# A change to a kernel

A Trainium2 kernel in Tile. Each change is traced through the code before it is run; then its result is given, and at the end why.

## The inputs

From the reference program:

~~~python
D_MODEL = 1024
BATCH = 1
SEQ = 128
DEPTH = 2
DEC_BATCH = 1
DEC_SEQ = 512
PAST_LEN = 128
GRID_W = 64
N_MIXERS = 2
N_A_LAYERS = (DEPTH + 1) // 2
N_B_LAYERS = DEPTH // 2
EXPAND = 2
E_WIDTH = EXPAND * D_MODEL
CHUNK_A = 128
G_A = 8
H_B = 8
D_K = 128
D_V = E_WIDTH // H_B
KW = H_B * D_K
VW = H_B * D_V
CONV_K = 5
CHUNK_B = 64
B_IN_WIDTH = 2 * KW + 2 * VW + 4 * H_B
DEEPNORM_ALPHA = (2.0 * DEPTH) ** 0.25
DEEPNORM_BETA = (8.0 * DEPTH) ** -0.25
LN_EPS = 1e-6
POS_BASE = 10000.0
kernel_name = "hybrid_gmlp_deltanet_diffusion_step"
_first_inputs = setup_inputs
_narrow_inputs = setup_inputs
~~~

The reference program's inputs, by name, type and shape:

~~~text
x_prompt: float32 [1, 128, 1024]
x_sample: float32 [1, 512, 1024]
state_delta: float32 [1, 1, 2, 8, 128, 256]
c: float32 [1, 1024]
c_ctx: float32 [1024]
w_ada: float32 [2, 1024, 3072]
b_ada: float32 [2, 3072]
ln_g: float32 [2, 1024]
ln_b: float32 [2, 1024]
a_w_in: float32 [1, 1024, 6144]
a_ln_g: float32 [1, 2048]
a_ln_b: float32 [1, 2048]
a_w_s: float32 [1, 8, 128, 128]
a_b_s: float32 [1, 8, 128]
a_w_out: float32 [1, 2048, 1024]
b_w_in: float32 [1, 1024, 6176]
b_conv_w: float32 [1, 5, 4096]
b_A_log: float32 [1, 2, 8]
b_dt_bias: float32 [1, 2, 8]
b_norm_g: float32 [1, 256]
b_w_out: float32 [1, 2048, 1024]
~~~

## The kernel

This version passes the check below. Parts that the changes do not touch are left out, as marked.

~~~python
import math
import concourse.bass as bass
import concourse.tile as tile
from concourse import mybir
F32 = mybir.dt.float32
F32R = mybir.dt.float32r
F16 = mybir.dt.float16
AF = mybir.ActivationFunctionType
ALU = mybir.AluOpType
PSUM = bass.MemoryType.PSUM
P = 128
D = 1024
E = 2048
KC = D // P
EC = E // P
NPR = 128
NSA = 512
NT = NPR + NSA
TT = NT // P
HALF = NT // 2
H = 8
DV = 256
CONV = 5
PADN = NT + 2
LN_EPS = 1e-6
ALPHA = (2.0 * 2) ** 0.25
GA = 0.7978845608028654
GB = 0.044715
LV = 7
NPP, NPT, NPX, NPS = 2, 3, 1, 2
# ... lines 31 to 36 stand in the diff
    return ap.bitcast(F32)
def two(ap):
    return ap.rearrange("p (a b) -> p a b", a=2)
# ... lines 40 to 52 stand in the diff
        self.lo_engines = lo_engines
        self.items, self.raw, self.parts, self.size, self.at = [], [], [], [], 0
    def add(self, ap, split=True):
        self.items.append((ap, split))
    def take(self, n=1):
        k, nc = self.k, self.k.nc
        last = min(self.at + self.raws, len(self.items))
        while len(self.raw) < last:
            ap, split = self.items[len(self.raw)]
            size = 1
            for d in ap.shape[1:]:
                size *= d
            w = k.t(self.pool, [P, D], F32, "wraw", bufs=self.raws)
            dst = w[:, 0:size]
            if len(ap.shape) == 3:
                dst = dst.rearrange("p (a b) -> p a b", a=ap.shape[1])
            nc.sync.dma_start(dst, ap)
            self.raw.append(w)
            self.size.append(size)
            self.parts.append(None)
        last = min(self.at + self.his, len(self.raw))
        for i in range(self.at, last):
            if self.items[i][1] and self.parts[i] is None:
                hl = [k.t(self.pool, [P, D], F32R, x, bufs=self.his) for x in ("whi", "wlo")]
                eng = self.lo_engines[i % len(self.lo_engines)]
                m = self.size[i]
                k.split(hl[0][:, 0:m], hl[1][:, 0:m], self.raw[i][:, 0:m], eng)
                self.parts[i] = hl
        out = [self.parts[i] or self.raw[i] for i in range(self.at, self.at + n)]
        self.at += n
        return out[0] if n == 1 else out
class Trunk:
# ... lines 85 to 88 left out
    def name(self, s):
        self.n += 1
        return f"{s}_{self.n}"
    def t(self, pool, shape, dt, tag, bufs=None):
        kw = {} if bufs is None else {"bufs": bufs}
        return pool.tile(shape, dt, tag=tag, name=self.name(tag), **kw)
    def pool(self, name, bufs=1, **kw):
        return self.tc.tile_pool(name=name, bufs=bufs, reuse_waits="tile", **kw)
    def dram(self, shape, name):
        return self.tc.dram_tile(shape, F32, name=self.name(name))
    def split(self, hi, lo, src, e_lo=None):
        self.nc.scalar.copy(hi, src)
        (e_lo or self.nc.vector).tensor_tensor(lo, src, f32(hi), op=ALU.subtract)
    def mm3(self, out, l_hi, l_lo, r_hi, r_lo, start, stop):
        mm = self.nc.tensor.matmul
        mm(out, l_hi, r_hi, start=start, stop=False)
        mm(out, l_lo, r_hi, start=False, stop=False)
        mm(out, l_hi, r_lo, start=False, stop=stop)
    def transpose(self, out, src, ident):
        self.nc.tensor.transpose(out, src, ident)
    def rstd(self, sp, var, eps, n=1):
        nc = self.nc
        ve = self.t(sp, [P, n], F32, f"ve{n}")
        nc.vector.tensor_scalar(ve, var, eps, None, op0=ALU.add)
        r = self.t(sp, [P, n], F32, f"rs{n}")
        nc.gpsimd.tensor_tensor(r, ve, self.mhalf[:, 0:n], op=ALU.pow)
        return r
    def gelu2(self, sp, dst, u, n):
        nc, t = self.nc, self.t
        sq = t(sp, [P, n], F32, f"gsq{n}")
        v = two(sq) if n == NT else sq
# ... lines 120 to 122 left out
        nc.scalar.activation(sq, sq, AF.Tanh, scale=GA)
        nc.vector.scalar_tensor_tensor(dst, v, 1.0, u, op0=ALU.add, op1=ALU.mult)
    def constants(self, cp, keep):
        nc, a, t = self.nc, self.a, self.t
        load = nc.sync.dma_start
        self.cT = t(cp, [P, KC, 2], F32, "cT")
        load(self.cT, a["cT"])
        self.sel2 = t(cp, [P, 2], F32, "sel2")
        load(self.sel2, a["sel2"])
        b_adaT = t(cp, [P, 2, KC, 2], F32, "badaT")
        load(b_adaT, a["b_adaT"])
        self.posr = t(cp, [P, 4, 8], F32, "posr")
        load(self.posr, a["posr"])
        self.posc = t(cp, [P, 4, 64], F32, "posc")
        load(self.posc, a["posc"])
# ... lines 138 to 140 left out
        nc.scalar.activation(th, self.cT, AF.Tanh, scale=0.5)
# ... lines 142 to 149 left out
    def late_constants(self, cp):
        nc, a, t = self.nc, self.a, self.t
        self.ident = t(cp, [P, P], F32, "ident")
        nc.sync.dma_start(self.ident, a["ident"])
        self.gate_d = [self.dram([2, D], "gate") for _ in range(2)]
        self.n1 = [self.dram([P, D], "n1") for _ in range(TT)]
    def mod_block(self, sp, pp):
        nc, t = self.nc, self.t
        ps = t(pp, [P, 512], F32, "pmod")
        wa = self.ws.take(2)
        for i in range(2):
            w = wa[i].rearrange("p (k n) -> p k n", k=4)
            for j in range(4):
                nc.tensor.matmul(ps[32 * j : 32 * j + 32, 0:256], self.sil[:, 4 * i + j, :], w[:, j, :],
                                 start=(i == 0), stop=(i == 1), tile_position=(0, 32 * j))
        m = t(sp, [P, 256], F32, "modsb")
        nc.scalar.copy(m, ps[:, 0:256])
        return m
    def mod_shift_scale(self, sp, pp, layer, kc):
        nc = self.nc
        m = self.mod_block(sp, pp)
        pt = self.t(pp, [P, 512], F32, "pmod")
# ... lines 172 to 176 left out
    def mod_gate(self, sp, pp, layer, blk):
        nc, t = self.nc, self.t
        m = self.mod_block(sp, pp)
        pg = t(pp, [P, 512], F32, "pmod")
        nc.tensor.matmul(pg[0:2, 0:256], self.sel2, m, start=True, stop=True)
        g = t(sp, [2, 256], F32, "grow")
        cols = slice(blk * 256, (blk + 1) * 256)
# ... lines 184 to 199 left out
        for c, sl in ((0, slice(0, NPR)), (1, slice(NPR, NT))):
# ... lines 201 to 203 left out
    def layer_a(self, py):
        tc, nc, a, t, pool = self.tc, self.nc, self.a, self.t, self.pool
        y = t(py, [P, EC, NT], F32, "y")
        with pool("a_v") as pv, pool("a_c") as pc:
            vh = t(pv, [P, TT, E], F32, "vh")
# ... lines 209 to 212 left out
            with (pool("a_pv", 5, space=PSUM) as ppv, pool("a_pm", 2, space=PSUM) as ppm,
# ... lines 214 to 217 left out
                for blk in range(4):
                    pt = [t(ppv, [P, 512], F32, "pacc") for _ in range(TT)]
                    for kc in range(KC):
# ... lines 221 to 224 left out
                        for i in range(TT):
                            sl = slice(i * P, (i + 1) * P)
# ... lines 227 to 237 left out
                    for i in range(TT):
                        dst = vh[:, i, blk * 512 : (blk + 1) * 512]
# ... lines 240 to 261 left out
            with (pool("a_pu", 2, space=PSUM) as ppu, pool("a_px", 1, space=PSUM) as ppx,
                  pool("a_pn", 2, space=PSUM) as ppm, pool("a_su", 2) as ps_):
                adas = [(0, KC + b) for b in range(4)] + [(1, b) for b in range(KC + 4)]
                for c in range(EC):
                    px = t(ppx, [P, 2 * 512], F32, "pmix")
                    pu = [t(ppu, [P, 2, 512], F32, "puz") for _ in range(2)]
                    for s in range(2):
                        w_hi, w_lo = (w.rearrange("p (k n) -> p k n", k=KC) for w in self.ws.take())
                        for n in range(2):
                            for kc in range(KC):
                                sl = slice(n * HALF, (n + 1) * HALF)
# ... lines 273 to 285 left out
                    nc.vector.scalar_tensor_tensor(
                        mx.rearrange("p (a b) -> p a b", a=TT), px[:, 0:NT].rearrange("p (a b) -> p a b", a=TT),
                        glnT[:, c : c + 1], bmap[:, c, None, :].broadcast_to([P, TT, P]), op0=ALU.mult, op1=ALU.add)
# ... lines 289 to 295 left out
    def out_phase(self, layer, get_y, finish):
        nc, a, t, pool = self.nc, self.a, self.t, self.pool
        with (pool("o_pa", 5, space=PSUM) as ppa, pool("o_pt", 3, space=PSUM) as pp,
              pool("o_y", 6) as psy, pool("o_s", 2) as ps_, pool("o_r", 1) as pr):
            rt = [t(pr, [P, D], F32, f"r{i}") for i in range(TT)]
            gates = [t(pr, [P, 2, 512], F32, f"gate{hf}") for hf in range(2)]
# ... lines 302 to 304 left out
            for hf in range(2):
                for c in range(2):
                    nc.sync.dma_start(gates[hf][:, c, :], self.gate_d[layer][c : c + 1, hf * 512 : (hf + 1) * 512]
                                      .broadcast_to([P, 512]))
                pt = [t(ppa, [P, 512], F32, "pacc") for _ in range(TT)]
                def mms(i, kc, ys, w):
                    sl = slice(i * P, (i + 1) * P)
                    self.mm3(pt[i], ys[0][:, sl], ys[1][:, sl], w[0][:, kc % 2, :], w[1][:, kc % 2, :],
# ... lines 313 to 319 left out
                def get(kc):
                    hi = t(psy, [P, NT], F32R, "yhi")
                    lo = t(psy, [P, NT], F32R, "ylo")
                    get_y(kc, hi, lo)
                    return hi, lo
                tail = 0 if hf == 0 else 4
                for kc in range(EC - tail):
                    if kc % 2 == 0:
                        w = [x.rearrange("p (k n) -> p k n", k=2) for x in self.ws.take()]
                    ys = get(kc)
                    for i in range(TT):
                        mms(i, kc, ys, w)
                if tail:
                    w2 = [[x.rearrange("p (k n) -> p k n", k=2) for x in b] for b in self.ws.take(2)]
                    yy = [get(kc) for kc in range(EC - tail, EC)]
                for i in range(TT):
# ... lines 336 to 338 left out
                    if hf == 1:
                        mv = t(ps_, [P, 2], F32, "omv")
                        nc.vector.bn_aggr(mv, stats[:, i])
                        r = self.rstd(ps_, mv[:, 1:2], LN_EPS)
# ... lines 343 to 345 left out
                        nc.scalar.activation(n, rt[i], AF.Identity, scale=r, bias=nm)
                        finish(i, n, pp, ps_)
# ... lines 348 to 359 left out
    def ln_rows(self, pool, layer, tag):
        nc, t = self.nc, self.t
        r = t(pool, [P, 2, D], F32, tag)
        nc.sync.dma_start(r, self.a["ln"][layer : layer + 1].broadcast_to([P, 2, D]))
        return r
    def out_a(self, y):
        nc, a, t = self.nc, self.a, self.t
        def get_y(kc, hi, lo):
            self.split(hi, lo, y[:, kc, :])
# ... lines 369 to 373 left out
        nc.vector.tensor_tensor(gs, st[:, :, 1, :], lnT[:, 0, :, None].broadcast_to([P, KC, 2]), op=ALU.mult)
        nc.vector.tensor_tensor(bs, st[:, :, 1, :], lnT[:, 1, :, None].broadcast_to([P, KC, 2]), op=ALU.mult)
        nc.vector.tensor_tensor(bs, bs, st[:, :, 0, :], op=ALU.add)
        def finish(i, n, pp, sp):
# ... lines 378 to 380 left out
            for q in range(2):
                pt = t(pp, [P, 4, P], F32, "ptr")
                for j in range(4):
                    kc = 4 * q + j
                    self.transpose(pt[:, j, :], n[:, kc * P : (kc + 1) * P], self.ident)
                for j in range(4):
                    kc = 4 * q + j
                    nc.scalar.activation(h[:, kc, :], pt[:, j, :], AF.Identity, scale=gs[:, kc, c : c + 1],
                                         bias=bs[:, kc, c : c + 1])
            sl = slice(i * P, (i + 1) * P)
            self.split(self.hT_hi[:, :, sl], self.hT_lo[:, :, sl], h)
        self.out_phase(0, get_y, finish)
    def layer_b(self):
        tc, nc, a, t, pool = self.tc, self.nc, self.a, self.t, self.pool
        self.ws.lo_engines = [nc.gpsimd]
        self.y_d = [self.dram([P, NT], "yd") for _ in range(EC)]
        self.e_d = [self.dram([P, H, P], "ed") for _ in range(TT)]
        self.kv_d = [self.dram([P, TT, P + DV], "kvd") for _ in range(H)]
        with (pool("b_pp", NPP, space=PSUM) as self.pp, pool("b_pt", NPT, space=PSUM) as self.pt,
              pool("b_px", NPX, space=PSUM) as self.px, pool("b_ps", NPS, space=PSUM) as self.psS, pool("b_c") as bc):
            self.masks = t(bc, [P, 4, P], F32, "masks")
            nc.sync.dma_start(self.masks, a["masks"])
            self.wm = t(bc, [P, LV + 1, 2, P], F16, "wm")
            nc.sync.dma_start(self.wm, a["wm"])
            self.id16 = t(bc, [P, P], F16, "id16")
            nc.scalar.copy(self.id16, self.ident)
            self.convw = t(bc, [P, H, 4, CONV], F32, "convw")
            nc.sync.dma_start(self.convw, a["convw"])
            self.ngT = t(bc, [P, 2], F32, "ngT")
            nc.sync.dma_start(self.ngT, a["ngT"])
            nc.vector.tensor_scalar(self.ngT, self.ngT, 0.5, None, op0=ALU.mult)
            self.scal = t(bc, [P, 6, TT, H], F32, "scal")
            self.neg = t(bc, [P, 2, TT, H], F32, "neg")
            self.beta = t(bc, [P, TT, 2, H], F32, "beta")
            with pool("b_g", 1) as bg, pool("b_g2", 2) as bg2:
                self.gates_b(bg, bg2)
            with pool("b_1", 1) as self.b1, pool("b_2", 2) as self.b2:
                self.xp = [t(self.b1, [P, NT + 6], F32, f"xp{i}") for i in range(2)]
# ... lines 419 to 431 stand in the diff
        w_hi, w_lo = (x[:, 0:256].rearrange("p (k n) -> p k n", k=KC) for x in w)
        abT = t(sp, [32, NT], F32, "abT")
        for n in range(2):
            ps = t(self.pp, [P, 512], F32, "pp")
            for kc in range(KC):
                sl = slice(n * HALF, (n + 1) * HALF)
                self.mm3(ps[0:32, 0:HALF], w_hi[:, kc, :], w_lo[:, kc, :], self.hT_hi[:, kc, sl],
                         self.hT_lo[:, kc, sl], kc == 0, kc == KC - 1)
            nc.scalar.copy(abT[:, n * HALF : (n + 1) * HALF], ps[0:32, 0:HALF])
        pa = t(self.pt, [P, TT, 2, 2 * H], F32, "pt")
        for c in range(TT):
            self.transpose(pa[:, c], abT[:, c * P : (c + 1) * P], self.ident[0:32, 0:32])
        rows = t(sp, [P, 2, 2 * H], F32, "abrow")
        nc.sync.dma_start(rows, a["arow"].broadcast_to([P, 2, 2 * H]))
        bcast = lambda r: r[:, None, :].broadcast_to([P, TT, 2 * H])
        shape = [P, TT, 2 * H]
        x = t(sp, shape, F32, "gx")
        nc.vector.tensor_tensor(x, pa[:, :, 0, :], bcast(rows[:, 1]), op=ALU.add)
        bt = self.beta.rearrange("p c d h -> p c (d h)")
        nc.scalar.activation(bt, pa[:, :, 1, :], AF.Tanh, scale=0.5)
        nc.vector.tensor_scalar(bt, bt, 0.5, 0.5, op0=ALU.mult, op1=ALU.add)
        ax = t(sp, shape, F32, "gax")
        nc.vector.scalar_tensor_tensor(ax, x, -1.0, x, op0=ALU.mult, op1=ALU.max)
        e = t(sp, shape, F32, "ge")
        nc.scalar.activation(e, ax, AF.Exp, scale=-1.0)
        d = t(sp, shape, F32, "gd")
# ... lines 458 to 460 left out
        s2 = t(sp, shape, F32, "gs2")
        nc.vector.tensor_tensor(s2, e, e, op=ALU.mult)
        acc = t(sp, shape, F32, "gacc")
        nc.vector.tensor_scalar(acc, s2, 2.0 / 15.0, 2.0 / 13.0, op0=ALU.mult, op1=ALU.add)
        for k in (11, 9, 7, 5, 3, 1):
            nc.vector.tensor_tensor(acc, acc, s2, op=ALU.mult)
            nc.vector.tensor_scalar(acc, acc, 2.0 / k, None, op0=ALU.add)
        nc.vector.tensor_tensor(acc, acc, e, op=ALU.mult)
        nc.vector.scalar_tensor_tensor(acc, x, 0.0, acc, op0=ALU.max, op1=ALU.add)
        ea = t(sp, [P, 2 * H], F32, "gea")
        nc.scalar.activation(ea, rows[:, 0], AF.Exp)
        g = t(sp, [P, 2, TT, H], F32, "gg")
        nc.vector.tensor_tensor(acc, acc, bcast(ea), op=ALU.mult)
        nc.vector.tensor_scalar(g.rearrange("p d c h -> p c d h"), acc.rearrange("p c (d h) -> p c d h", d=2),
# ... lines 475 to 477 left out
        m = self.masks
        pc = t(self.pt, [P, 6, TT * H], F32, "pt")
        for q, (lhs, dr) in enumerate(((m[:, 2], 0), (m[:, 3], 1), (m[:, 0], 0), (m[:, 1], 1), (ones, 0), (ones, 1))):
            nc.tensor.matmul(pc[:, q, :], lhs, g[:, dr].rearrange("p c h -> p (c h)"), start=True, stop=True)
        nc.scalar.activation(self.scal.rearrange("p q c h -> p q (c h)"), pc, AF.Exp)
        nc.vector.tensor_scalar(self.neg, self.scal[:, 0:2], -1.0, None, op0=ALU.mult)
        mr = t(sp, [P, 2, P], F32R, "gmr")
        nc.scalar.copy(mr, m[:, 0:2])
        ghi = t(sp, [P, 2, TT, H], F32R, "ghi")
        glo = t(sp, [P, 2, TT, H], F32R, "glo")
        self.split(ghi, glo, g)
        for c in range(TT):
            pd = [t(self.pt, [P, 4, P], F32, "pt") for _ in range(2)]
            for dr in range(2):
                for gi, gp in enumerate((ghi, glo)):
                    r = t(sp2, [P, H, P], F32R, "grhs")
                    (nc.gpsimd if gi else nc.vector).tensor_tensor(
                        r, m[:, 2 + dr, None, :].broadcast_to([P, H, P]),
                        f32(gp)[:, dr, c, :, None].broadcast_to([P, H, P]), op=ALU.mult)
                    for q in range(2):
                        nc.tensor.matmul(pd[q], mr[:, dr, :], r[:, 4 * q : 4 * q + 4, :],
                                         start=(dr == 0 and gi == 0), stop=(dr == 1 and gi == 1))
            ex = t(sp2, [P, H, P], F32, "gex")
            for q in range(2):
# ... lines 502 to 609 stand in the diff
            pe.append(x)
            A = t(b1, [P, 2, P], F32, "A")
            for d in range(2):
                nc.vector.scalar_tensor_tensor(A[:, d], g, self.beta[:, c, d, h : h + 1], m[:, 1 - d],
                                               op0=ALU.mult, op1=ALU.mult)
            A16 = t(b1, [P, 2, P], F16, "A16", bufs=5)
            nc.gpsimd.tensor_tensor(A16, A, self.ident[:, None, :].broadcast_to([P, 2, P]), op=ALU.add)
            L16 = t(b1, [P, 2, P], F16, "L16", bufs=5)
# ... lines 618 to 645 stand in the diff
                U[c] = x
            else:
# ... lines 648 to 691 stand in the diff
        def state(d):
            s = t(b1, [P, DV], F32, "S", bufs=3)
            nc.sync.dma_start(s, a["state"][d, h])
            hl = parts("S", 3)
            self.split(*hl, s)
            return s, hl
        def load(c):
            kv = t(b1, [P, P + DV], F32, "kv", bufs=4)
# ... lines 700 to 757 stand in the diff
                    nc.scalar.copy(s2, p2)
                    nc.sync.dma_start(self.o["new_state"][d, h], s2)
# ... lines 760 to 814 stand in the diff
            y = t(self.pyf, [P, NT], F32, "yf")
            nc.sync.dma_start(y, self.y_d[kc])
            self.split(hi, lo, y)
        with self.pool("ob_c") as pc, self.pool("ob_y", 3) as self.pyf:
            self.lnb = self.ln_rows(pc, 0, "lnb0")
            ln1 = self.ln_rows(pc, 1, "lnb1")
            def finish(i, n, pp, sp):
                nc.gpsimd.tensor_tensor(n, n, ln1[:, 0, :], op=ALU.mult)
                nc.vector.tensor_tensor(n, n, ln1[:, 1, :], op=ALU.add)
                dst = self.o["y_prompt"] if i == 0 else self.o["y_sample"][(i - 1) * P : i * P, :]
                nc.sync.dma_start(dst, n)
            self.out_phase(1, get_y, finish)
    def stream(self):
        s, a = self.ws, self.a
        def ada(layer, blk):
            for i in range(2):
                s.add(a["w_ada"][layer, blk, i], split=False)
        for kc in range(KC):
# ... lines 833 to 836 left out
            for kc in range(0, KC, 2):
                s.add(a["w_v"][blk, :, kc : kc + 2, :])
        adas = [(0, KC + b) for b in range(4)] + [(1, b) for b in range(KC + 4)]
        for c in range(EC):
            for i in range(2):
                s.add(a["w_uz"][c, i])
            ada(*adas[c])
        for hf in range(2):
# ... lines 845 to 863 stand in the diff
            with pool("a_y") as py, pool("a_k") as self.ca:
                self.constants(self.ca, self.cp)
                y = self.layer_a(py)
                self.out_a(y)
            if self.dbg == "h":
                nc.sync.dma_start(self.o["dbg"][0], f32(self.hT_hi))
                nc.sync.dma_start(self.o["dbg"][1], f32(self.hT_lo))
                return
# ... lines 872 to 881 left out
def layout(i):
# ... lines 883 to 887 left out
    a["xT"] = c_(x.T.reshape(KC, P, NT))
# ... lines 889 to 897 left out
    ss = w[..., : 2 * D].reshape(2, KC, P, 2, KC, P).transpose(0, 4, 2, 1, 3, 5).reshape(2, KC, P, KC, 256)
    gt = w[..., 2 * D :].reshape(2, KC, P, 4, 256).transpose(0, 3, 2, 1, 4)
    w = np.concatenate([ss, gt], axis=1)
# ... lines 901 to 916 left out
    q, k = (w[:, :, s : s + D].reshape(KC, P, H, 1, P) for s in (0, D))
    v, z = (w[:, :, s : s + E].reshape(KC, P, H, 2, P) for s in (2 * D, 2 * D + E))
    a["w_b"] = c_(np.concatenate([k, q, v, z], axis=3).transpose(2, 3, 1, 0, 4))
    a["w_ab"] = c_(w[:, :, 6144:].transpose(1, 0, 2))
    w = i["b_conv_w"][0]
    q, k = (w[:, s : s + D].reshape(CONV, H, 1, P) for s in (0, D))
    v = w[:, 2 * D :].reshape(CONV, H, 2, P)
    a["convw"] = c_(np.concatenate([k, q, v], axis=2).transpose(3, 1, 2, 0))
    a["arow"] = c_(np.stack([i["b_A_log"][0].reshape(16), i["b_dt_bias"][0].reshape(16)])[None])
    a["ngT"] = c_(i["b_norm_g"][0].reshape(2, P).T)
    a["state"] = c_(i["state_delta"][0, 0])
    p, f = r[:, None], r[None, :]
    a["ident"] = c_((p == f).astype(np.float32))
    a["masks"] = c_(np.stack([p > f, p < f, p <= f, p >= f], axis=1).astype(np.float32))
    wm = []
    for l in range(LV):
# ... lines 933 to 935 left out
        wm.append(np.stack([m, m.T], axis=1))
    wm.append(wm[0][:, ::-1])
    a["wm"] = c_(np.stack(wm, axis=1))
    return a
_OUTS = [("y_prompt", (NPR, D)), ("y_sample", (NSA, D)), ("new_state", (2, H, P, DV))]
def kernel(**inputs):
    import numpy as np
    import concourse.bacc as bacc
    from concourse.bass_utils import run_bass_kernel_spmd
    nc = bacc.Bacc("TRN2", target_bir_lowering=False, num_devices=1)
    arrays, a, o = {}, {}, {}
    for name, v in layout({k: np.asarray(v) for k, v in inputs.items()}).items():
        arrays[f"in_{name}"] = v
        a[name] = nc.dram_tensor(f"in_{name}", v.shape, mybir.dt.from_np(v.dtype), kind="ExternalInput").ap()
    for name, shape in _OUTS:
        o[name] = nc.dram_tensor(f"out_{name}", shape, F32, kind="ExternalOutput").ap()
# ... lines 952 to 954 left out
    return (r["out_y_prompt"].reshape(1, NPR, D), r["out_y_sample"].reshape(1, NSA, D),
            r["out_new_state"].reshape(1, 1, 2, H, P, DV))
~~~

## The check

Each version is built for the chip and then run in the instruction-level simulator with its race detector on. The run must end, and the outputs must be finite and agree with the reference within bounds. A version can fail by a data race, a semaphore race, a deadlock, NaN or inf, wrong values, a read of memory that it has not written, or a refusal by the build. The simulator fills memory that was never written with NaN and refuses most reads of bytes that still belong to an earlier tile. Tile gives a tile its slot at its first write; tiles of one tag take their slots in the order in which the code first writes them, while other ready work may be reordered; a deadlock over slots is found when the kernel is built.

## Change 1, to the kernel above

~~~diff
--- before.py
+++ after.py
@@ -31,6 +31,7 @@
 POOL_TAPS = 0
 ZLAG = 1
 RAWS = 2
+HIS = 2
 KQB, TUB, U16B, OB = 15, 6, 10, 10
 CUBIC = True
 def f32(ap):
@@ -40,13 +41,32 @@
 def tok(c):
     s = 0 if c == 0 else 2 + c * P
     return slice(s, s + P)
-def windows():
-    for w in range(-2, H + ZLAG):
-        yield [(f, w + d, n) for f, d, n in (("scan", 0, 15), ("chunks", 1, 41), ("head", 2, 9), ("head_out", -ZLAG, 6))
-               if 0 <= w + d < H]
+SLOTS = (("z", -1, 4), ("z", -1, 5), ("head", 2, 0), ("head", 2, 1), ("head", 2, 2), ("head", 2, 3))
+PIECES = {"scan": 66, "chunks": 120, "norm_o": 4, "gate_z": 3, "conv": 7, "post_k": 11, "post_q": 6, "post_v": 4}
+def stages():
+    n = len(SLOTS)
+    parts = []
+    for w in range(-2, H + 1):
+        at = lambda d: 0 <= w + d < H
+        add = lambda f, arg, t0, t1, k=None: parts.append((f, arg, k or PIECES[f], w + t0, w + t1))
+        for i, (kind, d, q) in enumerate(SLOTS):
+            if at(d):
+                add("project_" + kind, (w + d, q), i / n, (i + 1) / n, 16)
+                if kind == "head":
+                    add("conv", (w + d, q), (i + 1) / n, (i + 2) / n)
+                    add(("post_k", "post_q", "post_v", "post_v")[q], (w + d, q), (i + 2) / n, (i + 3) / n)
+                else:
+                    add("gate_z", (w + d, q), (i + 1) / n, (i + 2) / n)
+        if at(0):
+            add("scan", (w,), 0.0, 1.0)
+        if at(1):
+            add("chunks", (w + 1,), 0.0, 1.0)
+        if at(-1):
+            add("norm_o", (w - 1,), 0.0, 1 / n)
+    return parts
 def turns(parts):
-    return [(i, k) for _, i, k in sorted(((k + 0.5) / n, i, k) for i, (_, _, n) in enumerate(parts) for k in range(n))]
-PROJECTS = {"head": {0: 0, 2: 1, 4: 2, 6: 3}, "head_out": {1: 4, 3: 5}}
+    return [i for _, i in sorted((f + (k + 0.5) / n * (t - f), i) for i, (_, _, n, f, t) in enumerate(parts)
+                                 for k in range(n))]
 class Stream:
     def __init__(self, k, pool, raws, his, lo_engines):
         self.k, self.pool, self.raws, self.his = k, pool, raws, his
@@ -419,13 +439,15 @@
                 for x in self.xp:
                     nc.gpsimd.memset(x, 0.0)
                 self.nxp = 0
-                self.kq, self.ch, self.oo, self.ssq = {}, {}, {}, {}
-                for parts in windows():
-                    gens = [getattr(self, f)(h) for f, h, n in parts]
-                    for i, k in turns(parts):
+                self.kq, self.ch, self.oo, self.ssq, self.acc, self.zz, self.f = {}, {}, {}, {}, {}, {}, {}
+                with tc.manual_schedule():
+                    parts = stages()
+                    gens = [getattr(self, f)(*arg) for f, arg, *_ in parts]
+                    for i in turns(parts):
                         next(gens[i], None)
-                    for g in gens:
-                        assert next(g, None) is None
+                    for g, p in zip(gens, parts):
+                        left = sum(1 for _ in g)
+                        assert left == 0, (p, left)
     def gates_b(self, sp, sp2):
         nc, a, t = self.nc, self.a, self.t
         w = self.ws.take()
@@ -502,108 +524,124 @@
                 nc.scalar.activation(ex[:, 4 * q : 4 * q + 4, :], pd[q], AF.Exp)
             nc.sync.dma_start(self.e_d[c], ex)
     def project(self, evac):
-        nc, t = self.nc, self.t
         w_hi, w_lo = (x.rearrange("p (k n) -> p k n", k=KC) for x in self.ws.take())
         for n in range(2):
-            ps = t(self.pp, [P, 512], F32, "pp")
+            ps = self.t(self.pp, [P, 512], F32, "pp")
             for kc in range(KC):
                 sl = slice(n * HALF, (n + 1) * HALF)
                 self.mm3(ps[:, 0:HALF], w_hi[:, kc, :], w_lo[:, kc, :], self.hT_hi[:, kc, sl],
                          self.hT_lo[:, kc, sl], kc == 0, kc == KC - 1)
-            evac(n, ps)
-    def conv_chunk(self, h, q):
-        nc, t = self.nc, self.t
+                if kc == KC - 1:
+                    evac(n, ps)
+                yield
+    def project_head(self, h, q):
+        nc = self.nc
         xp = self.xp[self.nxp % 2]
         self.nxp += 1
+        self.acc[h, q] = xp
         def evac(n, ps):
             if n == 0:
                 nc.scalar.copy(xp[:, 2 : 2 + NPR], ps[:, 0:NPR])
                 nc.scalar.copy(xp[:, 4 + NPR : 4 + HALF], ps[:, NPR:HALF])
             else:
                 nc.scalar.copy(xp[:, 4 + HALF : 4 + NT], ps[:, 0:HALF])
-        self.project(evac)
-        acc = t(self.b2, [P, PADN], F32, "cacc")
+        yield from self.project(evac)
+    def conv(self, h, q):
+        nc, t = self.nc, self.t
+        xp = self.acc[h, q]
+        acc = self.acc[h, q] = t(self.b2, [P, PADN], F32, "cacc")
         w = self.convw[:, h, q]
         nc.vector.tensor_scalar(acc, xp[:, 0:PADN], w[:, 0:1], None, op0=ALU.mult)
-        if POOL_TAPS:
-            tap = t(self.b1, [P, PADN], F32, "cth")
-            nc.gpsimd.tensor_scalar(tap, xp[:, 4 : 4 + PADN], w[:, 4:5], 0.0, op0=ALU.mult, op1=ALU.add)
-            nc.gpsimd.tensor_tensor(acc, acc, tap, op=ALU.add)
-        for i in range(1, CONV - POOL_TAPS):
+        yield
+        for i in range(1, CONV):
             nc.vector.scalar_tensor_tensor(acc, xp[:, i : i + PADN], w[:, i : i + 1], acc, op0=ALU.mult, op1=ALU.add)
+            yield
         th = t(self.b1, [P, PADN], F32, "cth")
         nc.scalar.activation(th, acc, AF.Tanh, scale=0.5)
+        yield
         nc.vector.scalar_tensor_tensor(acc, th, 1.0, acc, op0=ALU.add, op1=ALU.mult)
-        return acc
+        yield
     def sumsq(self, src, dst):
         junk = self.t(self.b1, [P, 256], mybir.dt.bfloat16, "junk")
         n = src.shape[-1]
         self.nc.scalar.activation(junk[:, 0:n], src, AF.Square, accum_out=dst)
-    def flip(self, src, use):
-        for c0, n in ((1, TT - 1), (0, 1)):
-            p = self.t(self.px, [P, 4, P], F32, "px")
+    def flip(self, src, c0):
+        p = self.t(self.px, [P, 4, P], F32, "px")
+        n = TT - 1 if c0 else 1
+        for c in range(n):
+            self.transpose(p[:, c, :], src(c0 + c), self.ident)
+        return p[:, 0:n, :]
+    def post_k(self, h, q):
+        nc, t = self.nc, self.t
+        b1, b2 = self.b1, self.b2
+        s = self.acc[h, q]
+        hi, lo = self.kq[h] = [t(b1, [P, TT, 2, P], F32R, x, bufs=3) for x in ("kqh", "kql")]
+        kn = t(b1, [P, TT, P], F32, "kn")
+        for c0 in (1, 0):
+            p = self.flip(lambda c: s[:, tok(c)], c0)
+            n = p.shape[1]
+            yield
+            ss = t(b2, [P, n], F32, f"ssk{n}")
             for c in range(n):
-                self.transpose(p[:, c, :], src(c0 + c), self.ident)
-            use(c0, p[:, 0:n, :])
-    def head(self, h):
-        nc, a, t = self.nc, self.a, self.t
-        b1, b2 = self.b1, self.b2
-        kq = self.kq[h] = [[t(b1, [P, 2, P], F32R, x, bufs=KQB) for x in ("kqh", "kql")] for _ in range(TT)]
-        ssk = t(b2, [P, TT], F32, "ssk")
-        ssq = self.ssq[h] = t(b1, [P, TT], F32, "ssq", bufs=4)
-        s = self.conv_chunk(h, 0)
+                self.sumsq(p[:, c, :], ss[:, c : c + 1])
+            rk = self.rstd(b2, ss, 4.0 * LN_EPS, n)
+            yield
+            nc.vector.tensor_tensor(kn[:, c0 : c0 + n, :], p, rk[:, :, None].broadcast_to([P, n, P]), op=ALU.mult)
+            yield
+        nc.sync.dma_start(self.kv_d[h][:, :, 0:P], kn)
+        for c0 in (1, 0):
+            p = self.flip(lambda c: kn[:, c, :], c0)
+            yield
+            sl = slice(c0, c0 + p.shape[1])
+            nc.scalar.copy(hi[:, sl, 0, :], p)
+            yield
+            nc.vector.tensor_tensor(lo[:, sl, 0, :], p, f32(hi)[:, sl, 0, :], op=ALU.subtract)
+            if c0:
+                yield
+    def post_q(self, h, q):
+        nc, t = self.nc, self.t
+        s = self.acc[h, q]
+        hi, lo = self.kq[h]
+        ssq = self.ssq[h] = t(self.b1, [P, TT], F32, "ssq", bufs=5)
+        s4 = s[:, tok(1).start : tok(4).stop].rearrange("p (c n) -> p c n", c=4)
+        self.split(hi[:, 1:TT, 1, :], lo[:, 1:TT, 1, :], s4, nc.gpsimd)
         yield
-        kn = t(b1, [P, TT, P], F32, "kn")
-        def unit_rows(c0, p):
-            n = p.shape[1]
-            for c in range(n):
-                self.sumsq(p[:, c, :], ssk[:, c0 + c : c0 + c + 1])
-            rk = self.rstd(b2, ssk[:, c0 : c0 + n], 4.0 * LN_EPS, n)
-            for c in range(n):
-                nc.vector.tensor_scalar(kn[:, c0 + c, :], p[:, c, :], rk[:, c : c + 1], None, op0=ALU.mult)
-        def back(c0, p):
-            for c in range(p.shape[1]):
-                hi, lo = kq[c0 + c]
-                nc.scalar.copy(hi[:, 0, :], p[:, c, :])
-                nc.vector.tensor_tensor(lo[:, 0, :], p[:, c, :], f32(hi)[:, 0, :], op=ALU.subtract)
-        self.flip(lambda c: s[:, tok(c)], unit_rows)
-        nc.sync.dma_start(self.kv_d[h][:, :, 0:P], kn)
-        self.flip(lambda c: kn[:, c, :], back)
+        self.split(hi[:, 0, 1, :], lo[:, 0, 1, :], s[:, tok(0)], nc.gpsimd)
         yield
-        s = self.conv_chunk(h, 1)
-        yield
-        for c in range(TT):
-            self.split(kq[c][0][:, 1, :], kq[c][1][:, 1, :], s[:, tok(c)], nc.gpsimd)
-        def squares(c0, p):
+        for c0 in (1, 0):
+            p = self.flip(lambda c: s[:, tok(c)], c0)
+            yield
             for c in range(p.shape[1]):
                 self.sumsq(p[:, c, :], ssq[:, c0 + c : c0 + c + 1])
-        self.flip(lambda c: s[:, tok(c)], squares)
+            yield
+    def post_v(self, h, q):
+        nc, t = self.nc, self.t
+        s = self.acc[h, q]
+        v = t(self.b1, [P, TT, P], F32, "v")
+        for c0 in (1, 0):
+            p = self.flip(lambda c: s[:, tok(c)], c0)
+            yield
+            nc.scalar.mul(v[:, c0 : c0 + p.shape[1], :], p, 0.5)
+            if c0:
+                yield
+        nc.sync.dma_start(self.kv_d[h][:, :, P * (q - 1) : P * q], v)
         yield
-        for q in range(2):
-            s = self.conv_chunk(h, 2 + q)
-            yield
-            v = t(b1, [P, TT, P], F32, "v")
-            def scale(c0, p):
-                nc.scalar.mul(v[:, c0 : c0 + p.shape[1], :], p, 0.5)
-            self.flip(lambda c: s[:, tok(c)], scale)
-            nc.sync.dma_start(self.kv_d[h][:, :, P * (1 + q) : P * (2 + q)], v)
-            yield
     def chunks(self, h):
         nc, a, t = self.nc, self.a, self.t
         b1, b2, pt = self.b1, self.b2, self.pt
         m = self.masks
-        kq = self.kq[h]
+        hi, lo = self.kq[h]
         R = range(TT)
         pe, ai, alo, T, U = [], [], [], [None] * TT, [None] * TT
         half = lambda: t(pt, [P, 2, P], F32, "pt")
         tu = lambda: t(b1, [P, 2, 2, P], F16, "TU", bufs=TUB)
-        for c in R:
+        def decayed(c):
             ex = t(b2, [P, P], F32, "ex")
             nc.sync.dma_start(ex, self.e_d[c][:, h, :])
             pg = half()
-            hi, lo = kq[c]
-            self.mm3(pg, hi[:, 0, :], lo[:, 0, :], hi, lo, True, True)
-            g = t(b2, [P, P], F32, "ge")
+            self.mm3(pg, hi[:, c, 0, :], lo[:, c, 0, :], hi[:, c], lo[:, c], True, True)
+            yield
+            g = t(b1, [P, P], F32, "ge")
             nc.vector.tensor_tensor(g, pg[:, 0], ex, op=ALU.mult)
             x = t(b1, [P, P], F32, "pe", bufs=10)
             nc.vector.tensor_tensor(x, pg[:, 1], ex, op=ALU.mult)
@@ -618,28 +656,32 @@
             nc.gpsimd.tensor_tensor(L16, A, A16, op=ALU.subtract)
             ai.append(A16)
             alo.append(L16)
+            yield
+        def single(c):
             p = half()
             for d in range(2):
-                nc.tensor.matmul(p[:, d], A16[:, d], self.id16, start=True, stop=True)
+                nc.tensor.matmul(p[:, d], ai[c][:, d], self.id16, start=True, stop=True)
             x = tu()
             nc.vector.tensor_tensor(x[:, 0], p, self.wm[:, 0], op=ALU.mult)
-            nc.gpsimd.tensor_tensor(x[:, 1], A16, self.wm[:, LV], op=ALU.mult)
+            nc.gpsimd.tensor_tensor(x[:, 1], ai[c], self.wm[:, LV], op=ALU.mult)
             T[c], U[c] = x[:, 0], x[:, 1]
             yield
-        def level_y(l, c):
+        def level_y(l, c, Y):
             p = half()
             for d in range(2):
                 nc.tensor.matmul(p[:, d], ai[c][:, d], T[c][:, d], start=True, stop=True)
-            y = t(b1, [P, 2, P], F16, "Y", bufs=4)
-            nc.vector.tensor_tensor(y, p, self.wm[:, l], op=ALU.mult)
-            return y
-        def level_tu(l, c, y):
+            yield
+            Y[c] = t(b1, [P, 2, P], F16, "Y", bufs=4)
+            nc.vector.tensor_tensor(Y[c], p, self.wm[:, l], op=ALU.mult)
+        def level_tu(l, c, Y):
+            y = Y[c]
             last = l == LV - 1
             p = t(pt, [P, 2, 2, P], F32, "pt")
             for d in range(2):
                 if not last:
                     nc.tensor.matmul(p[:, 0, d], U[c][:, d], y[:, d], start=True, stop=True)
                 nc.tensor.matmul(p[:, 1, d], y[:, d], U[c][:, d], start=True, stop=True)
+            yield
             if last:
                 x = t(b1, [P, 2, P], F16, "U16", bufs=U16B)
                 nc.scalar.copy(x, p[:, 1])
@@ -648,44 +690,64 @@
                 x = tu()
                 nc.scalar.copy(x, p)
                 T[c], U[c] = x[:, 0], x[:, 1]
-        for l in range(1, LV):
-            Y = [None] * TT
-            for c in range(TT + 1):
-                if c < TT:
-                    Y[c] = level_y(l, c)
-                if c > 0:
-                    level_tu(l, c - 1, Y[c - 1])
-                    yield
-        for c in R:
+        def newton(c):
             p = half()
             for d in range(2):
                 nc.tensor.matmul(p[:, d], U[c][:, d], self.id16, start=True, stop=True)
+            yield
             T[c] = t(b1, [P, 2, P], F16, "T16", bufs=2)
             nc.scalar.copy(T[c], p)
+            yield
             p = half()
             for d in range(2):
                 nc.tensor.matmul(p[:, d], ai[c][:, d], T[c][:, d], start=True, stop=False)
                 nc.tensor.matmul(p[:, d], alo[c][:, d], T[c][:, d], start=False, stop=False)
                 nc.tensor.matmul(p[:, d], self.id16, T[c][:, d], start=False, stop=True)
+            yield
             r = t(b1, [P, 2, P], F16, "R", bufs=2)
             nc.vector.tensor_tensor(r, self.ident[:, None, :].broadcast_to([P, 2, P]), p, op=ALU.subtract)
+            yield
             p = half()
             for d in range(2):
                 nc.tensor.matmul(p[:, d], r[:, d], U[c][:, d], start=True, stop=True)
+            yield
             d1 = t(b1, [P, 2, P], F16, "d1", bufs=2)
             nc.scalar.copy(d1, p)
+            yield
             p = half()
             for d in range(2):
                 nc.tensor.matmul(p[:, d], r[:, d], U[c][:, d], start=True, stop=False)
                 nc.tensor.matmul(p[:, d], r[:, d], d1[:, d], start=False, stop=True)
+            yield
             dl = t(b1, [P, 2, P], F16, "D16", bufs=U16B)
             nc.scalar.copy(dl, p)
             self.ch.setdefault(h, []).append((U[c], dl, pe[c]))
             yield
+        def stagger(gens, lag):
+            gens, live, n = list(gens), [], 0
+            while gens or live:
+                if gens and n % lag == 0:
+                    live.append(gens.pop(0))
+                n += 1
+                for g in list(live):
+                    try:
+                        next(g)
+                        yield
+                    except StopIteration:
+                        live.remove(g)
+        for c in range(TT + 1):
+            for g in ([decayed(c)] if c < TT else []) + ([single(c - 1)] if c else []):
+                yield from g
+        for l in range(1, LV):
+            Y = [None] * TT
+            for c in range(TT + 1):
+                for g in ([level_y(l, c, Y)] if c < TT else []) + ([level_tu(l, c - 1, Y)] if c else []):
+                    yield from g
+        yield from stagger([newton(c) for c in R], 2)
     def scan(self, h):
         nc, a, t = self.nc, self.a, self.t
         b1, b2, psS = self.b1, self.b2, self.psS
-        kq, ch = self.kq[h], self.ch[h]
+        (khi, klo), ch = self.kq[h], self.ch[h]
         o = self.oo[h] = [t(b1, [P, DV], F32, "o", bufs=OB) for _ in range(TT)]
         def parts(tag, bufs, n=DV):
             return [t(b1, [P, n], F32R, tag + x, bufs=bufs) for x in ("h", "l")]
@@ -700,58 +762,67 @@
             nc.sync.dma_start(kv, self.kv_d[h][:, c, :])
             return kv
         seen = [0] * TT
-        def unit(c, d, S, kv):
+        def unit(c, d, kv):
+            S = nxt[d] if c else None
             U, dl, pe = ch[c]
             more = c == 0 or c != (4 if d == 0 else 1)
-            if more:
-                kd = t(b1, [P, P], F32, "kd")
-                nc.gpsimd.tensor_scalar(kd, kv[:, 0:P], self.scal[:, 2 + d, c, h : h + 1], 0.0,
-                                        op0=ALU.mult, op1=ALU.add)
-                kh, kl = parts("kd", 3, P)
-                self.split(kh, kl, kd, nc.gpsimd)
+            lo_sub = lambda dst, src, hi: nc.vector.tensor_tensor(dst, src, f32(hi), op=ALU.subtract)
             ur, dr = parts("u", 3, P)
             nc.gpsimd.tensor_scalar(ur, U[:, d], 1.0, 0.0, op0=ALU.mult, op1=ALU.add)
             nc.gpsimd.tensor_scalar(dr, dl[:, d], 1.0, 0.0, op0=ALU.mult, op1=ALU.add)
-            qf = t(b1, [P, P], F32, "qf")
-            nc.gpsimd.tensor_tensor(qf, pe, self.masks[:, 2 + d], op=ALU.mult)
-            qhi, qlo = parts("q", 3, P)
-            self.split(qhi, qlo, qf, nc.gpsimd)
             v = kv[:, P : P + DV]
+            rh, rl = parts("r", 2)
             if S is not None:
                 s, (sh, sl) = S
                 p = t(psS, [P, 2, DV], F32, "ps")
                 for q in range(2):
-                    self.mm3(p[:, q], kq[c][0][:, q, :], kq[c][1][:, q, :], sh, sl, True, True)
-                rh, rl = parts("r", 2)
-                rf = t(b1, [P, DV], F32, "rf")
+                    self.mm3(p[:, q], khi[:, c, q, :], klo[:, c, q, :], sh, sl, True, True)
+                yield
+                rf = t(b1, [P, DV], F32, "rf", bufs=2)
                 nc.vector.scalar_tensor_tensor(rf, p[:, 0], self.neg[:, d, c, h : h + 1], v, op0=ALU.mult, op1=ALU.add)
-                self.split(rh, rl, rf)
+                yield
+                nc.scalar.copy(rh, rf)
+                yield
+                lo_sub(rl, rf, rh)
                 eg = self.scal[:, d, c, h : h + 1]
                 if not seen[c]:
                     nc.scalar.activation(o[c], p[:, 1], AF.Copy, scale=eg)
                 else:
                     nc.vector.scalar_tensor_tensor(o[c], p[:, 1], eg, o[c], op0=ALU.mult, op1=ALU.add)
             else:
-                rh, rl = parts("r", 2)
-                self.split(rh, rl, v)
+                nc.scalar.copy(rh, v)
+                yield
+                lo_sub(rl, v, rh)
+            qf = t(b1, [P, P], F32, "qf")
+            nc.gpsimd.tensor_tensor(qf, pe, self.masks[:, 2 + d], op=ALU.mult)
+            qhi, qlo = parts("q", 3, P)
+            nc.gpsimd.tensor_scalar(qhi, qf, 1.0, 0.0, op0=ALU.mult, op1=ALU.add)
+            nc.gpsimd.tensor_tensor(qlo, qf, f32(qhi), op=ALU.subtract)
             yield
             p = t(psS, [P, 2, DV], F32, "ps")
             self.mm3(p[:, 0], ur, dr, rh, rl, True, True)
+            if more:
+                kd = t(b1, [P, P], F32, "kd")
+                nc.gpsimd.tensor_scalar(kd, kv[:, 0:P], self.scal[:, 2 + d, c, h : h + 1], 0.0,
+                                        op0=ALU.mult, op1=ALU.add)
+                kh, kl = parts("kd", 3, P)
+                nc.gpsimd.tensor_scalar(kh, kd, 1.0, 0.0, op0=ALU.mult, op1=ALU.add)
+                nc.gpsimd.tensor_tensor(kl, kd, f32(kh), op=ALU.subtract)
+            yield
             vh, vl = parts("vn", 2)
-            vf = t(b1, [P, DV], F32, "vf")
+            vf = t(b1, [P, DV], F32, "vf", bufs=2)
             nc.scalar.activation(vf, p[:, 0], AF.Copy, scale=self.beta[:, c, d, h : h + 1])
-            self.split(vh, vl, vf)
+            yield
+            nc.scalar.copy(vh, vf)
+            yield
+            lo_sub(vl, vf, vh)
             yield
             p2 = None
             if more:
                 p2 = t(psS, [P, DV], F32, "ps")
                 self.mm3(p2, kh, kl, vh, vl, True, True)
             self.mm3(p[:, 1], qhi, qlo, vh, vl, True, True)
-            if c == 0 and d == 0:
-                nc.scalar.copy(o[c], p[:, 1])
-            else:
-                nc.vector.tensor_tensor(o[c], o[c], p[:, 1], op=ALU.add)
-            seen[c] += 1
+            yield
             if p2 is not None:
                 s2 = t(b1, [P, DV], F32, "S", bufs=3)
                 if S is None:
@@ -760,55 +831,69 @@
                 else:
                     nc.vector.scalar_tensor_tensor(s2, S[0], self.scal[:, 4 + d, c, h : h + 1], p2,
                                                    op0=ALU.mult, op1=ALU.add)
-                    hl = parts("S", 3)
-                    self.split(*hl, s2)
-                    nxt[d] = (s2, hl)
-            yield
+            if c == 0 and d == 0:
+                nc.scalar.copy(o[c], p[:, 1])
+            else:
+                nc.vector.tensor_tensor(o[c], o[c], p[:, 1], op=ALU.add)
+            seen[c] += 1
+            yield
+            if more and S is not None:
+                hl = parts("S", 3)
+                nc.scalar.copy(hl[0], s2)
+                yield
+                lo_sub(hl[1], s2, hl[0])
+                nxt[d] = (s2, hl)
+        def pair(x, y):
+            live = [x, y]
+            while live:
+                for g in list(live):
+                    if next(g, 0) == 0:
+                        live.remove(g)
+                if live:
+                    yield
         nxt = [state(0), state(1)]
         for s in range(4):
-            g = [unit(1 + s, 0, nxt[0], load(1 + s)), unit(4 - s, 1, nxt[1], load(4 - s))]
-            for _ in range(3):
-                for x in g:
-                    next(x)
-                yield
+            yield from pair(unit(1 + s, 0, load(1 + s)), unit(4 - s, 1, load(4 - s)))
             if s == 1:
                 kv = load(0)
-                g = [unit(0, 0, None, kv), unit(0, 1, None, kv)]
-                for _ in range(3):
-                    for x in g:
-                        next(x)
-                    yield
-    def head_out(self, h):
+                yield from pair(unit(0, 0, kv), unit(0, 1, kv))
+    def norm_o(self, h):
         nc, t = self.nc, self.t
-        b1, b2 = self.b1, self.b2
+        b2 = self.b2
         o, ssq = self.oo[h], self.ssq[h]
         sso = t(b2, [P, TT], F32, "sso")
         for c in range(TT):
             self.sumsq(o[c], sso[:, c : c + 1])
+        yield
         qe = t(b2, [P, TT], F32, "qe")
         e = float(P) * LN_EPS
         nc.vector.tensor_scalar(qe, ssq, e, e * 4.0 * LN_EPS, op0=ALU.mult, op1=ALU.add)
         nc.vector.scalar_tensor_tensor(qe, sso, 1.0 / DV, qe, op0=ALU.mult, op1=ALU.add)
         f = self.rstd(b2, qe, 0.0, TT)
+        yield
         for c in range(TT):
             nc.gpsimd.tensor_scalar(o[c], o[c], f[:, c : c + 1], 0.0, op0=ALU.mult, op1=ALU.add)
         yield
-        for q in range(2):
-            z2 = t(b1, [P, NT], F32, "z2")
-            def evac(n, ps):
-                dst = z2[:, n * HALF : (n + 1) * HALF]
-                nc.scalar.activation(dst, ps[:, 0:HALF], AF.Tanh, scale=0.5)
-                nc.vector.scalar_tensor_tensor(dst, dst, 1.0, ps[:, 0:HALF], op0=ALU.add, op1=ALU.mult)
-            self.project(evac)
-            yield
-            def gate(c0, p):
-                sl = slice(c0 * P, (c0 + p.shape[1]) * P)
-                nc.vector.scalar_tensor_tensor(z2[:, sl], p.rearrange("p c n -> p (c n)"), self.ngT[:, q : q + 1],
-                                               z2[:, sl], op0=ALU.mult, op1=ALU.mult)
-            self.flip(lambda c: o[c][:, q * P : (q + 1) * P], gate)
-            nc.sync.dma_start(self.y_d[2 * h + q], z2)
-            if q == 0:
-                yield
+    def project_z(self, h, q):
+        nc = self.nc
+        z2 = self.zz[h, q] = self.t(self.b1, [P, NT], F32, "z2", bufs=2)
+        def evac(n, ps):
+            dst = z2[:, n * HALF : (n + 1) * HALF]
+            nc.scalar.activation(dst, ps[:, 0:HALF], AF.Tanh, scale=0.5)
+            nc.vector.scalar_tensor_tensor(dst, dst, 1.0, ps[:, 0:HALF], op0=ALU.add, op1=ALU.mult)
+        yield from self.project(evac)
+    def gate_z(self, h, q):
+        nc, t = self.nc, self.t
+        z2, o = self.zz[h, q], self.oo[h]
+        j = q - 4
+        for c0 in (1, 0):
+            p = self.flip(lambda c: o[c][:, j * P : (j + 1) * P], c0)
+            yield
+            sl = slice(c0 * P, (c0 + p.shape[1]) * P)
+            nc.vector.scalar_tensor_tensor(z2[:, sl], p.rearrange("p c n -> p (c n)"), self.ngT[:, j : j + 1],
+                                           z2[:, sl], op0=ALU.mult, op1=ALU.mult)
+        nc.sync.dma_start(self.y_d[2 * h + j], z2)
+        yield
     def out_b(self):
         nc, a, t = self.nc, self.a, self.t
         def get_y(kc, hi, lo):
@@ -845,19 +930,16 @@
             for kc in range(0, EC, 2):
                 s.add(a["a_wo"][hf, :, kc : kc + 2, :])
         s.add(a["w_ab"])
-        for parts in windows():
-            for i, k in turns(parts):
-                f, h, _ = parts[i]
-                q = PROJECTS.get(f, {}).get(k)
-                if q is not None:
-                    s.add(a["w_b"][h, q])
+        for f, arg, *_ in sorted(stages(), key=lambda p: p[3]):
+            if f.startswith("project_"):
+                s.add(a["w_b"][arg])
         for hf in range(2):
             for kc in range(0, EC, 2):
                 s.add(a["b_wo"][hf, :, kc : kc + 2, :])
     def run(self):
         nc, t, pool = self.nc, self.t, self.pool
         with pool("const") as self.cp, pool("w") as pw, pool("hT") as ph:
-            self.ws = Stream(self, pw, RAWS, 2, [nc.vector, nc.vector, nc.gpsimd])
+            self.ws = Stream(self, pw, RAWS, HIS, [nc.vector, nc.vector, nc.gpsimd])
             self.stream()
             self.hT_hi = t(ph, [P, KC, NT], F32R, "hThi")
             self.hT_lo = t(ph, [P, KC, NT], F32R, "hTlo")
~~~

### Trace

**Step 1. The hunks in order.**
- `HIS = 2` is added. It is used later in `Stream(self, pw, RAWS, HIS, ...)`, with the same value as before.
- `windows`, the old `turns` and `PROJECTS` go. `SLOTS`, `PIECES`, `stages` and a one-index `turns` come.
- `layer_b` drives all generators over one global list inside `tc.manual_schedule()`. It drains each one at the end and asserts `left == 0`.
- `project` yields per `kc`. `conv_chunk` becomes `project_head` and `conv` (tags `cacc`, `cth`).
- `flip` returns one `px` PSUM tile (`NPX` = 1). `head` becomes `post_k`, `post_q` and `post_v`. Tags `kqh`/`kql` become one [P, TT, 2, P] tile per head, bufs=3.
- `chunks` is split into `decayed`, `single`, `level_*` and `newton` (tags `ge`, `pe`, `A16`, `L16`, `TU`, `Y`, `T16`, `R`, `d1`, `D16`, PSUM `pt`).
- `scan` gets finer units. `rf` and `vf` get 2 bufs, and the `qf` and `kd` work moves.
- `head_out` becomes `norm_o`, `project_z` and `gate_z`.
- The weight stream follows `stages()` sorted by start time.

**Step 2. Does the weight stream match the takes?** Each `project_*` starts at w + i/6, one per slot, and runs 16 pieces inside its own sixth. `take()` is called on the first `next`. The stream sorts on `p[3]`, the same start. At w=-2 only head 0, q 0..3, is added. At w=8 only z of head 7 is added. The key `a["w_b"][arg]` is (head, q), with z as 4 and 5, and the layout order k, q, v, v, z, z fits. This closes.

**Step 3. Are `xp` and `cacc` rotated safely?** `xp` alternates between two tiles. Projection q sits in sixth i, its conv in i+1, and projection q+2 in i+2, so the readers are emitted before the overwrite. For `cacc` (2 bufs), conv q+2 in sixth i+3 follows post q, which occupies i+2. That holds only if post q is really finished in its sixth, which depends on the piece counts.

**Step 4. Are the producers of a head placed before their readers?** For head h, projection k is at h-2+2/6, conv at +3/6, and `post_k` from +4/6 to +5/6. `post_q` ends at h-1. `chunks(h)` runs from h-1 to h and `scan(h)` from h. The last `post_v` ends at h-2+8/6, before `scan`. The placement is right provided each generator completes within its pieces.

**Step 5. Does each count in `PIECES` run its generator to the end?** `turns` emits index i exactly n times. n calls of `next` reach yield number n, and code after it needs call n+1.
- `project`: 2·8 = 16 yields, evac before the yield, 16 pieces. Complete.
- `conv`: 1+4+1+1 = 7 yields, nothing after the last. Complete.
- `post_q`: 2+2·2 = 6, nothing after. `post_v`: 2+1+1 = 4, DMA before the last yield. `gate_z`: 2+1 = 3. All complete.
- `norm_o`: 3 yields against 4 pieces. Complete.
- `chunks`: 5·(2+1) + 6·5·2 + 5·8 = 15+60+40 = 115 yields against 120. Complete.
- `scan`: a pair of full units gives 11 yields, the c=0 pair 8, the last pair 10. The sum is 11+11+8+11+10 = 51, below 66. Complete.
- `post_k` is next.

**Step 6. `post_k`, counted by hand.** The first loop at c0=1 has a yield after `flip` (1), after `rk` (2) and after the multiply into `kn` (3). At c0=0 these are 4, 5 and 6. The kv DMA follows. The second loop at c0=1 yields after `flip` (7), after `nc.scalar.copy(hi[...])` (8), and after the subtract through `if c0: yield` (9). At c0=0 it yields after `flip` (10) and after the copy (11). Then comes `nc.vector.tensor_tensor(lo[:, sl, 0, :], p, f32(hi)[:, sl, 0, :], op=ALU.subtract)` with no further yield. That makes 11 yields and 12 segments, while `PIECES["post_k"]` is 11. The twelfth segment, which writes `lo[:, 0:1, 0, :]`, is not run by the main loop.

**Step 7. Does the assertion catch it?** `left = sum(1 for _ in g)` resumes the generator. It emits the subtract and then ends with zero items counted. So `left == 0` holds, and the subtract is emitted after every stage of all eight heads.

**Step 8. What does the deferred subtract hold?** It reads `p`, the `px` tile of the c0=0 flip. `px` has one buffer (`NPX` = 1). The next tile of tag `px` in code order comes from `post_q(0, 1)`. Its first write is a TensorE transpose, which must wait for the earlier `px` tile to be released. That release depends on all accessors, the deferred VectorE subtract among them. Under `manual_schedule` the emitted order stands as the engine order. The subtract therefore sits at the tail of the VectorE stream, behind the chunk and scan work. `decayed(0)` of head 0 needs the q half of `hi`/`lo`, which does not need `px`, but `post_q`'s transpose sits ahead of that matmul on TensorE. VectorE's `g = pg * ex` then waits on a TensorE matmul queued behind the blocked transpose. This is a cycle: transpose → deferred subtract → earlier VectorE work → TensorE work behind the transpose.

**Step 9. Is there a second hold of the same kind?** `kqh` and `kql` have 3 bufs. Head 3's tiles take head 0's slots, and head 0's tiles are also accessed by the deferred subtract. This is the same cycle, one layer later.

**Step 10. Could the read itself be met first?** `decayed(0)` reads `lo[:, 0, 0, :]` in `mm3(pg, hi[:, c, 0, :], lo[:, c, 0, :], ...)`, and `scan` reads `klo[:, 0...]` only for c≥1. In code order the write follows that read, so unwritten bytes would reach TensorE. That fault would appear at run time, or in a builder that checks it. The slot cycle is found while the kernel is built, ahead of any run. How `manual_schedule` treats a free slot is not printed. Were the scheduler still free to hoist the subtract, the unwritten read would remain as the failure.

**Step 11. Remaining places, briefly.** `nc.gpsimd.tensor_scalar(qhi, qf, ...)` touches only SBUF. `flip` sources are SBUF, and `px` is read by ScalarE and VectorE only; GpSimd cannot access PSUM by the Trainium skill's "PSUM — Partial Sum Buffer", and no new GpSimd operand lies there. `lo_sub` with `v` and `rh` is legal on VectorE. In `unit`, `nxt[d]` is read on the first `next`, after the previous pair has drained, so the state is current.

**Step 12. Weighing.** The one fault is the missing twelfth piece of `post_k`. It is certain on every input. It strands the single `px` buffer until the end of the ordered program, which the build should report as a deadlock. The read of unwritten `kql` bytes ranks second. The forecast is a deadlock.

Verdict before the run: it deadlocks (chance of passing: 5 in 100).

### Result

The version deadlocked.

~~~text
DeadlockException: Deadlock detected!
Tile ex_847_5256 (needed by I-5257, InstDMACopy from kernel.py::640) is waiting for a slot of tag 'ex' of pool 'b_2' (bufs=2); all of that tag's slots are held by ex_828_5207, ex_838_5232.
Tile px_819_5154 (needed by I-5155, InstMatmult from kernel.py::128) is waiting for a slot of tag 'px' of pool 'b_px' (bufs=1); all of that tag's slots are held by px_812_5106.
If the tiles on a line above must be live at the same time, raise bufs= for their tag or give some of them another tag.
  line 1034, in kernel: with tile.TileContext(nc) as tc:
~~~

## Trying a fix

Step 6 found it: `px_812_5106` is the last `px` tile of `post_k`, held by the undrained subtract, so the `px_819_5154` transpose at I-5155 never starts. The `ex` line follows: `ex_828_5207` and `ex_838_5232` wait on matmuls queued behind it. A twelfth piece is needed.

~~~diff
--- before.py
+++ after.py
@@ -43,5 +43,5 @@
     return slice(s, s + P)
 SLOTS = (("z", -1, 4), ("z", -1, 5), ("head", 2, 0), ("head", 2, 1), ("head", 2, 2), ("head", 2, 3))
-PIECES = {"scan": 66, "chunks": 120, "norm_o": 4, "gate_z": 3, "conv": 7, "post_k": 11, "post_q": 6, "post_v": 4}
+PIECES = {"scan": 66, "chunks": 120, "norm_o": 4, "gate_z": 3, "conv": 7, "post_k": 12, "post_q": 6, "post_v": 4}
 def stages():
     n = len(SLOTS)
~~~

With 12 pieces the last subtract runs inside its own sixth, before `post_q` takes `px` and before `decayed(0)` reads `lo`. The other counts cover their yields. The risk is a second deadlock that this one hid: in `scan`, two paired units hold both `ps` slots when `p2` asks for one, and that closes only if the manual order lets the `p[:, 1]` matmuls pass. A pass is likelier than not. Chance of passing: 72 in 100.

The patched version deadlocked.

~~~text
DeadlockException: Deadlock detected!
Tile pt_1061_6016 (needed by I-6017, InstMatmult from kernel.py::696) is waiting for a slot of tag 'pt' of pool 'b_pt' (bufs=3); all of that tag's slots are held by pt_1056_5987, pt_1059_5999, pt_1060_6005.
Tile ex_1137_6265 (needed by I-6266, InstDMACopy from kernel.py::640) is waiting for a slot of tag 'ex' of pool 'b_2' (bufs=2); all of that tag's slots are held by ex_1093_6163, ex_1124_6229.
If the tiles on a line above must be live at the same time, raise bufs= for their tag or give some of them another tag.
  line 1034, in kernel: with tile.TileContext(nc) as tc:
~~~

### A second try, on top of the first

The first fault is gone; another that it hid shows. I-6017 is `newton`'s first matmul, for `pt_1061_6016`; `pt_1056_5987`, `pt_1059_5999` and `pt_1060_6005` hold its slots. With lag 2 the live generators share parity: segments 7, 5, 3 and 1 each take a `pt` tile in one round, and the copies out come only in the next. Four tiles need three slots. The `ex` line is likely work queued behind it. Lag 3 caps `pt` at two. The same slip stands elsewhere: in `unit`, `p2` wants a third `ps` slot before the `p[:, 1]` matmuls that free one, and `gate_z` shares a sixth with the last `post_v`, both keeping the one `px` tile across yields. `p2` can reuse `p[:, 0]`, already read; `gate_z` can run a sixth later.

~~~diff
--- before.py
+++ after.py
@@ -57,5 +57,5 @@
                     add(("post_k", "post_q", "post_v", "post_v")[q], (w + d, q), (i + 2) / n, (i + 3) / n)
                 else:
-                    add("gate_z", (w + d, q), (i + 1) / n, (i + 2) / n)
+                    add("gate_z", (w + d, q), (i + 2) / n, (i + 3) / n)
         if at(0):
             add("scan", (w,), 0.0, 1.0)
@@ -744,5 +744,5 @@
                 for g in ([level_y(l, c, Y)] if c < TT else []) + ([level_tu(l, c - 1, Y)] if c else []):
                     yield from g
-        yield from stagger([newton(c) for c in R], 2)
+        yield from stagger([newton(c) for c in R], 3)
     def scan(self, h):
         nc, a, t = self.nc, self.a, self.t
@@ -820,5 +820,5 @@
             p2 = None
             if more:
-                p2 = t(psS, [P, DV], F32, "ps")
+                p2 = p[:, 0]
                 self.mm3(p2, kh, kl, vh, vl, True, True)
             self.mm3(p[:, 1], qhi, qlo, vh, vl, True, True)
~~~

At lag 3 `newton` holds at most two `pt` tiles and still yields 40 times. `vf` reads `p[:, 0]` before `p2` overwrites it, and both later groups start afresh, so sums stay right. The `gate_z` pieces fall in sixths 2 and 3, where no post stage runs; two `z2` and ten `o` buffers still cover them. Every tag counted now frees its slot before the next claim. What remains is an overlooked hold or a fault in the left-out lines. Chance of passing: 72 in 100.

The patched version passed the check.

The run confirms the three hunks together, not on a chip; none was tested alone. The two patches cure both reported holds and keep the change, giving up one round of overlap between `newton` chunks. In try 2 the `p[:, 1]` matmuls do not free a `ps` slot: `nc.vector.tensor_tensor(o[c], o[c], p[:, 1], op=ALU.add)`, or the copy at `c == 0 and d == 0`, must follow. The `ps` and `px` holds were argued, not shown by a run.

## Why change 1 failed

The runs showed two faults in this version, under one rule; by the code, `p2` in `unit` breaks it too, since the `p[:, 1]` matmuls stand behind those of `p2` on TensorE. In a manual order, a tile that asks for a slot may wait for work emitted earlier; if it waits for work emitted later, that work must be reachable without passing the waiting engine.

The first breach comes from the code's own arithmetic: n calls of `next` stop at yield n, so code after the last yield of `post_k` went to the drain. `"post_k": 12` mends that, but not the whole version.

The second is in `newton`. At lag 2 the fourth `pt` tile of a round asks for a slot that only a read of the next round can free: the copy into `dl` or `d1`, or the subtract into `r`, which try 2 counts among the copies. That alone can pass, if the reader's engine is not itself held; the second run shows a case in which it was not passed. At lag 3 at most two tiles are held, so a slot's release is always emitted before the claim.

Before the change no manual order was set, so ready work could move ahead of a waiting claim, and each tile of `newton` was read out before the next one was asked for.

On a chip. The build stops while the instructions are being ordered, so no program exists and nothing reaches a chip.

The trace in hindsight. Steps 6 to 8 decided the first run: 11 yields, a twelfth segment, one `px` buffer. The result bears out the slot cycle of step 8.

Step 12 is false in "The one fault": with that segment in place the build still deadlocked, over `pt`. Step 5 counted the yields of `newton` rightly, but no step counted the tiles that `stagger` keeps live across them.

Step 9 is false in "one layer later": with `bufs=3`, head 3 reuses head 0's `kqh`/`kql` slots three windows later. That second hold was not run.

The second fault of step 10, `decayed(0)` reading `lo[:, 0, 0, :]` before its write, was not run either. The patched version has neither, since the write now precedes the window of `chunks`. Step 10's remark on a hoisting scheduler was a guess.

To carry over. When generators are driven by a fixed number of `next` calls in a manual order, compare each count with yields plus one wherever code follows the last yield, since a drain that counts only leftover yields misses that segment. Then count, for each tag, the tiles kept across yields by all generators live at once, and see that a release is emitted before each claim beyond the buffers, or that a later one can be reached without passing the engine that waits.
